# A change to a kernel

A Trainium2 kernel in raw Bass. Each change is traced through the code before it is run; then its result is given, and at the end why.

## The inputs

From the reference program:

~~~python
D_MODEL = 1024
BATCH = 1
SEQ = 512
DEPTH = 2
N_MIXERS = 2
PLE_DIM = 256
ATT_HEADS = 16
ATT_HEAD_DIM = 64
ATT_WIDTH = ATT_HEADS * ATT_HEAD_DIM
QUERY_BLOCK = 128
REC_HEADS = 8
REC_KEY_DIM = 128
REC_VAL_DIM = 128
REC_WIDTH = REC_HEADS * REC_KEY_DIM
REC_VWIDTH = REC_HEADS * REC_VAL_DIM
CHUNK = 64
N_ATT_LAYERS = (DEPTH + 1) // 2
N_REC_LAYERS = DEPTH // 2
EPS = 1e-6
DEPTH_2 = 1
GRID_W = 64
F32 = jnp.float32
HY_WIDTH = D_MODEL // 4
NA_HEAD_DIM = 64
NA_WIDTH = D_MODEL // 2
NA_HEADS = NA_WIDTH // NA_HEAD_DIM
POOL_WIDTH = D_MODEL // 4
POOL_WINDOWS = (2, 4, 8, 16)
POOL_GROUPS = len(POOL_WINDOWS)
POOL_GROUP_DIM = POOL_WIDTH // POOL_GROUPS
IN_WIDTH = 3 * HY_WIDTH + 3 * NA_WIDTH + POOL_WIDTH
SHORT_CONV = 3
FILTER_EMB = 33
FILTER_BANDS = (FILTER_EMB - 1) // 2
FILTER_HIDDEN = 64
DECAY_FAST = 0.3
DECAY_SLOW = 1.5
DECAY_TARGET = 1e-2
NA_KH_MAX = 8
NA_KW = 16
N_EXPERTS = 16
EC_CAPACITY = 2
EXPERT_FF = 2 * D_MODEL
_drawn_inputs = setup_inputs
def setup_inputs(seed=0):
    out = dict(first_inputs(seed))
    for name, value in second_inputs(seed + 1).items():
        if name != "x":
            out[name + "_2"] = value
    return out
def setup_inputs(seed=0):
    import zlib
    import numpy as np
    out = dict(_drawn_inputs(seed))
    spreads = {}
    factors = {'norm1_g_2': 3.758,
     'hy_short_b_2': 5.734,
     'hy_f_b1_2': 7.269,
     'hy_f_b2_2': 6.978,
     'hy_f_freq_2': 8.0,
     'na_rpb_2': 8.0,
     'mix_norm_g_2': 5.281,
     'norm2_g_2': 6.831,
     'final_g_2': 2.952}
    for name, (base, spread) in spreads.items():
        noise = np.random.default_rng([zlib.crc32(name.encode()), seed]).standard_normal(out[name].shape)
        drawn = base * np.exp(spread * noise) if base else spread * noise
        out[name] = __import__('jax').numpy.asarray(drawn.astype(out[name].dtype))
    for name, factor in factors.items():
        out[name] = (out[name] * factor).astype(out[name].dtype)
    return out
~~~

## The kernel

This version passes the check below. Parts that the changes do not touch are left out, as marked.

~~~python
from contextlib import ExitStack
import numpy as np
import concourse.bass as bass
from concourse import mybir
F32 = mybir.dt.float32
I32 = mybir.dt.int32
ALU = mybir.AluOpType
ACT = mybir.ActivationFunctionType
AX = mybir.AxisListType.X
P = 128
T = 512
TT = T // P
# ... lines 13 to 20 left out
RPB_ROWS, RPB_COLS = 15, 31
NE = 16
CAP = 64
FF = 2048
PAIRS = NE // 2
# ... lines 26 to 32 left out
def constants():
    ident = np.eye(P, dtype=np.float32)
    causal = np.zeros((P, T), np.float32)
    r = np.arange(P)
    causal[:, T - P:] = np.where(r[None, :] > r[:, None], NEG, 0.0)
# ... lines 38 to 40 left out
    def window(first_query, first_key, keys):
        query, key = first_query + col[:, None], first_key + np.arange(keys)[None, :]
        start = np.clip(query - 8, 0, GW - 16)
        return np.where((key >= start) & (key < start + 16), 0.0, NEG).astype(np.float32)
    window = np.concatenate([window(16, 8, 32), window(0, 0, 24), window(48, 40, 24)], axis=1)
    slots = np.broadcast_to(np.arange(1, CAP + 1, dtype=np.float32), (P, CAP))
    slot = (np.arange(P) % CAP + 1).astype(np.float32)[:, None]
    table = np.concatenate([ident, causal, reset, window, slots, slot], axis=1)
    masks = np.zeros((P, LEVELS, 2, P // 2), np.int32)
    for level in range(LEVELS):
        half = 1 << level
# ... lines 52 to 78 left out
class Ledger:
    def __init__(self, jobs, banks, by_act, by_dve):
        self.jobs, self.banks = jobs, banks
# ... lines 82 to 89 left out
    def bank(self, name):
        return self.banks[self.index[name] % len(self.banks)]
    def nth(self, name):
        return self.index[name] + 1
    def drained(self, name):
        return self.drain_sem[self.reader[name]], self.rank[name]
    def reused(self, name):
        return self.index[name] >= len(self.banks)
    def freed(self, name):
        return self.drained(self.jobs[self.index[name] - len(self.banks)][0])
# ... lines 100 to 121 left out
def psum_jobs():
    def rows(name, first, second):
        yield (*name, 0), first
        yield (*name, 1), second
    def pre(n, i):
        yield from rows(("u", n, i), "dve", "dve")
# ... lines 128 to 141 left out
    def tail(layer, middle=()):
        def turned(i):
            yield from rows(("h", layer, i), "act", "dve")
        def ple(i):
            yield from rows(("ple", layer, i), "dve", "dve")
        for p in (1, 2, 6, 5, 3, 7):
            yield from row_joint("out", layer, p)
        out, gate = list(row_joint("out", layer, 4)), list(row_joint("gate", layer, 2))
# ... lines 150 to 185 left out
        for part in "abcd":
# ... lines 187 to 237 left out
        for part in "bcd":
# ... lines 239 to 244 left out
        for part in range(2):
# ... lines 246 to 249 left out
        for part in range(2):
# ... lines 251 to 270 left out
    yield from rows(("u", 3, 0), "dve", "act")
# ... lines 272 to 274 left out
    yield ("spread", 0), "act"
    yield from rows(("u", 3, 1), "dve", "act")
    yield from out2(2, 1)
    yield ("router", 1), "dve"
    yield ("out2", 3, 0, 0), "dve"
    yield from rows(("u", 3, 2), "dve", "act")
    for g in (2, 1):
        yield ("out2", 3, 0, g), "dve"
    yield ("spread", 1), "act"
    yield ("router", 2), "dve"
    for g in (0, 2):
        yield ("out2", 3, 1, g), "dve"
    yield ("spread", 2), "act"
    yield ("out2", 3, 1, 1), "dve"
    yield from rows(("u", 3, 3), "dve", "act")
# ... lines 290 to 298 stand in the diff
SLAB_NUMBER = {name: n for n, name in enumerate(EXPERT_SLABS)}
FREED_EARLY = {}
for _kind, _e, _r in EXPERT_SLABS:
    if (_kind == "up" and _r < 6 and _r % 2 == 1) or (_kind == "down" and _r < 3):
        FREED_EARLY[_kind, _e, _r] = len(FREED_EARLY) + 1
def moe_jobs():
    def gathered(q):
        for half in range(2):
            yield ("xs", q, half), "dve"
        yield ("affs", q), "dve"
    def added(q, halves=(0, 1)):
        for i in range(TT):
            for half in halves:
                yield ("add", q, i, half), "dve"
    yield ("xs", 0, 0), "dve"
    yield ("xs", 0, 1), "dve"
    yield ("affs", 0), "dve"
# ... lines 316 to 335 stand in the diff
def two_blocks(nc, a, out):
    ctx = ExitStack()
    with ctx:
        def sb(name, cols, dt=F32, rows=P):
            return ctx.enter_context(nc.sbuf_tensor(name, [rows, cols], dt))
        def sem(name):
            return ctx.enter_context(nc.semaphore(name))
        arena = sb("arena", 49152)
        def cut(off, *dims, rows=P):
            n = int(np.prod(dims))
            v = arena[0:rows, off:off + n]
            if len(dims) == 2:
                return v.rearrange("p (a b) -> p a b", a=dims[0])
            if len(dims) == 3:
                return v.rearrange("p (a b c) -> p a b c", a=dims[0], b=dims[1])
            return v
        H = cut(0, TT, D)
# ... lines 353 to 361 left out
        logf0 = [cut(46080 + T * n, T, rows=AH) for n in range(3)] + [cut(48640, T, rows=AH)]
# ... lines 363 to 388 left out
        zc, fwout = cut(39936, T, rows=33), cut(40448, T, rows=64)
        sine_x, sine_r, sine_1, sine_2 = [cut(off, T, rows=64) for off in (40960, 41472, 41984, 39936)]
# ... lines 391 to 397 left out
        cols_first = [cut(at, 2, 256) for at in (36864, 37376, 37888, 38400, 37888, 45584, 36096, 35584)]
        cols_u = [[cut(at, 256) for at in ats] for ats in
                  [(36352, 36608, 32272)] * 5 + [(46096, 46352, 46608)] + [(34816, 35072, 35328)] * 2]
        q2 = [cut(36864 + 1024 * n, T) for n in range(2)]
        k2 = [cut(37376 + 1024 * n, T) for n in range(2)]
        raw2 = cut(38912, NH, 256)
        odd_sum = [cut(31760 + 256 * n, 256) for n in range(2)]
        zrow, tmp2 = cut(40960, TT, 256), cut(41984, TT, 256)
        tmpA, tmpB = cut(41984, T), cut(42496, T)
        praw, psum_t, pdiff, invc = cut(43008, 2, T), cut(44032, T + 16), cut(44560, 2, T), cut(45584, 2, T)
        bias2 = [43008, 43008 + 640]
        strip_at, strip_w, strip_key, strip_bias = (0, 192, 448, 704), (192, 256, 256, 192), (0, 64, 192, 320), (256, 0, 0, 448)
        prob2 = [16384, 16384 + 896]
        pt2 = [18176, 18176 + 1024]
        mixT2 = cut(8192, KT, T)
# ... lines 413 to 424 stand in the diff
        yrow, ohT = cut(47616, D), cut(48640, T)
# ... lines 426 to 432 stand in the diff
        slot_of = tab[:, P + 2 * T + WIN + CAP:P + 2 * T + WIN + CAP + 1]
        cols = sb("cols", 93)
        pscale = cols[:, 91:93]
        gain_rows = cols[:, 83:91]
        gain_u = [cols[:, 0:8], cols[:, 8:16], cols[:, 16:24], cols[:, 24:32]]
        gain_mix = cols[:, 32:40]
        hyw = [cols[:, 40 + 6 * n:46 + 6 * n] for n in range(4)]
        skip = cols[:, 64:66]
        lb0, lb1 = cols[:, 66:74], cols[:, 74:82]
        rgain = cols[:, 82:83]
        small = sb("small", 352)
        ss, rstd = small[:, 0:12], small[:, 12:24]
        mx = small[:, 24:32]
        mx_last = small[:, 200:208]
        nmx = small[:, 32:40]
# ... lines 448 to 457 left out
        affs = [small[:, 267:271], small[:, 348:352]]
        tile_ss, tile_mean, tile_rstd, tile_tmp = [small[:, c:c + 12] for c in (272, 160, 172, 184)]
        ranks = sb("ranks", 56)
        counts, place_of = ranks[:, 0:48].rearrange("p (e i n) -> p e i n", e=2, i=TT), ranks[:, 48:56]
        wfl = sb("wfl", KT * AH)
        w_small = wfl[:, :].rearrange("p (k n) -> p k n", k=KT)
        bf = sb("bf", 1)
        fpar = sb("fpar", 3)
        row = sb("row", D)
        poolw = sb("poolw", 2 * P)
        fw = sb("fw", 64 + 64)
        banks = [ctx.enter_context(nc.psum_tensor(f"bank{n}", [P, T], F32)) for n in range(8)]
        filled, by_act, by_dve = sem("filled"), sem("drained_act"), sem("drained_dve")
        led = Ledger(list(psum_jobs()), banks, by_act, by_dve)
        nth, drained = led.nth, led.drained
# ... lines 473 to 481 left out
        def slab(name, src, kt, n, at, after, follows=None):
# ... lines 483 to 492 left out
        def half_slabs(tag, w, places, after, c0=0, follows=None):
            for s in range(2):
                slab((*tag, s), w_cols(w, c0 + 512 * s, 512), KT, 512, places[s], after[s],
# ... lines 496 to 577 left out
        moe_filled, moe_act, moe_dve = sem("moe_filled"), sem("moe_drained_act"), sem("moe_drained_dve")
        moe = Ledger(list(moe_jobs()), banks[4:4 + MOE_BANKS], moe_act, moe_dve)
        ff_filled, sil_ready, h_ready2 = sem("gate_up_filled"), sem("silu_ready"), sem("hidden_ready")
# ... lines 581 to 628 left out
        def _(sp):
# ... lines 630 to 632 left out
            for name, (src, kt, n, at, after, loaded) in slabs.items():
# ... lines 634 to 637 left out
                if name == ("bias",):
                    sp.wait_ge(scratch_written, 32 * NH)
                    for group in range(16):
                        half, r = divmod(group, 8)
                        rows = bass.AP(a["bias_rows"].tensor, 8 * 32 * RPB_ROWS * half + 32 * r,
                                       [[32 * RPB_ROWS, 8], [16 * 32 * RPB_ROWS, NH], [1, 256]])
                        sp.dma_start(raw2[8 * group:8 * group + 8, :, :], rows).then_inc(loaded, 16)
                    continue
# ... lines 646 to 651 left out
            def expert_slab(n):
                kind, e, r = EXPERT_SLABS[n]
                if kind == "up" and e == 0:
                    runs = (1 + (r < 4), FF // (1 + (r < 4)))
                    return (runs[0], 2, runs[1]), [first_rows(tag, r).rearrange("p (b n) -> p b n", b=runs[0]) for tag in ("w_gate_2", "w_up_2")]
                if kind == "up":
# ... lines 658 to 664 left out
            def slab_free(n):
                kind, e, r = EXPERT_SLABS[n]
                if n < LOOSE:
                    sp.wait_ge(w_read, n + 5)
                elif kind == "up" and r < 6:
                    sp.wait_ge(w_read, FREED_EARLY[kind, e, r | 1] + 8)
                elif kind == "up":
                    sp.wait_ge(ff_filled, 4 * e + 4)
                elif r < 3:
                    sp.wait_ge(w_read, FREED_EARLY[kind, e, r] + 8)
                else:
                    sp.wait_ge(moe_filled, moe.nth(("y", e)))
            for n in (0, 1, 2, 3, 7, 4, 5, 6, *range(WRING, len(EXPERT_SLABS))):
# ... lines 678 to 703 left out
                elif n < WRING + 4:
                    rows = shape[0] // 2
                    for half in range(2):
                        if n >= WRING:
                            sp.wait_ge(w_read, 2 * (n - WRING) + half + 1)
                        sp.dma_start(dst[:, rows * half:rows * half + rows, :], src[:, rows * half:rows * half + rows, :]
# ... lines 710 to 723 left out
        def _(pool):
# ... lines 725 to 745 left out
            pool.dma_start(tab[:, P:], a["table"][:, P:]).then_inc(tab_loaded, 16)
# ... lines 747 to 888 left out
            for n in range(2):
                for rows, at in ((slice(64, P), 768), (slice(0, 64), 896)):
                    pool.memset(cut(pt2[n] + at, P)[rows, :], 0.0).then_inc(edges_zeroed, 1)
# ... lines 892 to 918 left out
        def _(pe):
# ... lines 920 to 923 left out
            def tile_transposes(tag, i, src):
                for half in range(2):
                    bank = job_bank((*tag, i, half))
                    for k in range(4):
                        c = P * (4 * half + k)
                        mm = pe.transpose(bank[:, P * k:P * k + P], src[:, c:c + P], ident)
# ... lines 930 to 1105 left out
            def pair_scores0(m):
                for i in range(TT):
                    for n in range(2):
                        r = slice(AD * n, AD * n + AD)
# ... lines 1110 to 1112 left out
            def head_transposes(h):
                pe.wait_ge(probs_scaled, h + 1)
                for j in range(TT):
                    bank = job_bank(("pt0", h, j))
                    for i in range(j, TT):
                        mm = pe.transpose(bank[:, P * (i - j):P * (i - j) + P],
                                          cut(prob0[h % 2] + tri[i] + P * j, P), ident)
# ... lines 1120 to 1177 left out
            def head_turned(h):
                pe.wait_ge(head_scaled, h + 1)
                bank = job_bank(("t1", h))
                for c in range(TT):
                    mm = pe.transpose(bank[:, P * c:P * c + P], onorm[:, c, :], ident)
# ... lines 1183 to 1186 left out
            for h in range(RH):
# ... lines 1188 to 1203 left out
                for c in range(TT - 1):
                    mm = pe.transpose(bank[:, P * c:P * c + P], kd1[:, P * c:P * c + P], ident)
# ... lines 1206 to 1257 left out
            def pair_scores(m):
                pe.wait_ge(*drained(("cols", EARLY + m, "d")))
                for b in range(2):
                    both = [job_bank(("s2", 2 * m + n, b)) for n in range(2)]
                    for at, strip in ((0, 2 * b), (strip_w[2 * b], 2 * b + 1)):
                        w, key = strip_w[strip], strip_key[strip]
                        for n in range(2):
                            r = slice(AD * n, AD * n + AD)
# ... lines 1266 to 1269 left out
            def pair_transposes(m):
                for n in range(2):
# ... lines 1272 to 1275 left out
                    for at, s, c in ((0, 0, 64), (128, 1, 0), (256, 1, 128), (384, 2, 0)):
                        mm = pe.transpose(bank[:, at:at + P], strips[s][:, c:c + P], ident)
                    mm.then_inc(filled, 1)
                    bank = job_bank(("pt2", h, 1))
                    pe.transpose(bank[:, 0:P], strips[2][:, 128:256], ident)
                    pe.transpose(bank[:, P:2 * P], strips[3][:, 0:P], ident)
                    pe.transpose(bank[0:64, 2 * P:3 * P], strips[0][:, 0:64], ident)
                    pe.transpose(bank[0:64, 3 * P:4 * P], strips[3][:, 128:192], ident).then_inc(filled, 1)
# ... lines 1284 to 1316 left out
            for i in range(TT):
                bank = job_bank(("zt", i))
                for m in range(2):
                    mm = pe.transpose(bank[:, P * m:P * m + P], hy[:, 2 + m, 256 * (i // 2) + i % 2:256 * (i // 2) + 256:2], ident)
# ... lines 1321 to 1326 left out
            for m in range(1, NH // 2 + 1):
# ... lines 1328 to 1330 left out
                else:
# ... lines 1332 to 1337 left out
                    for n in range(2):
                        bank = job_bank(("conv", n))
                        inverse = [need_slab(pe, ("inverse", part)) for part in range(2)]
                        for odd in range(2):
                            c = slice(256 * odd, 256 * odd + 256)
# ... lines 1343 to 1388 left out
            def spread_affinities(i):
                bank = job_bank(("spread", i))
                pe.wait_ge(rt_out, i + 1)
                for e in range(2):
                    mm = pe.transpose(bank[:, P * e:P * e + P], aff[:, NE * i + e:NE * i + e + 1].broadcast_to([P, P]), ident)
                mm.then_inc(filled, 1)
            def clock_held(count):
                for n in range(count):
                    pe.matmul(led.bank(("out2", 3, 1, 2))[:, 0:256], ident, poolw[:, 0:256], start=True, stop=True)
# ... lines 1398 to 1424 left out
            for i in range(TT):
                mm = pe.transpose(bank[0:NE, P * i:P * i + P], aff[:, NE * i:NE * i + NE], ident)
# ... lines 1427 to 1434 left out
            def moe_bank(name):
                if moe.reused(name):
                    pe.wait_ge(*moe.freed(name))
                return moe.bank(name)
            def gather_blocks(name, first, count):
                rows = H if name[1] < 2 else hn
                if name[1] == 2:
                    pe.wait_ge(rows_kept, 1)
                bank = moe_bank(name)
                for k in range(count):
                    kq, odd = divmod(first + k, 2)
                    for i in range(TT):
                        mm = pe.matmul(bank[:, P * k:P * k + P], rows[:, i, 256 * kq + odd:256 * kq + 256:2], ohp[:, i, :],
                                       start=(i == 0), stop=(i == TT - 1))
                mm.then_inc(moe_filled, 1)
            def gather_affinities(q):
                bank = moe_bank(("affs", q))
                for n in range(2):
                    e = 2 * q + n
                    for i in range(TT):
                        for part in range(2):
                            mm = pe.matmul(bank[64 * part:64 * part + 64, 2 * n:2 * n + 2], ohp[:, i, CAP * n:CAP * n + CAP],
                                           small[:, 96 + NE * i + e:177 + i:80 - (NE - 1) * i - e], start=(i == 0), stop=(i == TT - 1))
                mm.then_inc(moe_filled, 1)
            def gather(q):
                pe.wait_ge(picks_ready, q + 1)
                gather_blocks(("xs", q, 0), 0, 4)
                gather_blocks(("xs", q, 1), 4, 4)
                gather_affinities(q)
            def scatter(q, halves=(0, 1), tiles=range(TT)):
                pe.wait_ge(*moe.drained(("y", NE - 1, halves[0]) if q == PAIRS - 1 else ("y", 2 * q + 1)))
                pe.wait_ge(*moe.drained(("where", q)))
                for i in tiles:
                    for half in halves:
                        bank = moe_bank(("add", q, i, half))
                        pe.matmul(bank[:, :], ohT[:, P * i:P * i + P], yrow[:, 512 * half:512 * half + 512], start=True, stop=True
                                  ).then_inc(moe_filled, 1)
            def slots_turned():
                bank = moe_bank(("slot",))
                pe.wait_ge(loop_ready, 1)
                for i in range(TT):
                    mm = pe.transpose(bank[:, NE * i:NE * i + NE], posT[:, P * i:P * i + P], ident[0:NE, 0:NE])
                mm.then_inc(moe_filled, 1)
            def where_first():
                bank = moe_bank(("where", 0))
                for i in range(TT):
                    for n in range(2):
                        at = TT * n + i
                        mm = pe.matmul(bank[64 * n:64 * n + 64, P * i:P * i + P], place_of[:, at:at + 1].broadcast_to([P, 64]), ident,
                                       start=True, stop=True)
                mm.then_inc(moe_filled, 1)
            def where(q):
                bank = moe_bank(("where", q))
                for n in range(2):
                    e = 2 * q + n
# ... lines 1490 to 1499 stand in the diff
                    else:
# ... lines 1501 to 1507 stand in the diff
                        mm.then_inc(w_read, 1)
                mm.then_inc(moe_filled, 1)
            pe.wait_ge(picks_ready, 1)
            gather_blocks(("xs", 0, 0), 0, 2)
            pe.wait_ge(*moe.drained(("xs", 0, 0)))
            for k in range(KT):
                if k == LOOSE:
                    pe.wait_ge(last_loaded[0], 48)
                else:
                    wgu = expert_weights(SLAB_NUMBER["up", 0, k], 1 + (k < 4), 2, FF // (1 + (k < 4)))
                if k == 2:
                    gather_blocks(("xs", 0, 1), 2, 2)
                    gather_affinities(0)
                    pe.wait_ge(*moe.drained(("xs", 0, 1)))
                if k == 3:
# ... lines 1523 to 1527 left out
                for f in range(4):
                    for part in range(2):
# ... lines 1530 to 1532 left out
                        else:
                            w = wgu[:, f // 2, part, 512 * (f % 2):512 * (f % 2) + 512] if k < 4 else wgu[:, 0, part, 512 * f:512 * f + 512]
                        mm = pe.matmul(banks[f][64 * part:64 * part + 64, :], xs[0][:, k, 0:CAP], w, start=(k == 0), stop=(k == KT - 1))
                    if k == KT - 1:
                        mm.then_inc(ff_filled, 1)
                    elif f == 3 or (f == 1 and k < 4):
                        mm.then_inc(w_read, 1)
            for e in range(NE):
                xe = xs[(e // 2) % 2]
                if e and e % 2 == 0:
                    pe.wait_ge(*moe.drained(("xs", e // 2, 1)))
                for kq in range(4 if e else 0):
                    wg = expert_weights(SLAB_NUMBER["up", e, 2 * kq], 2, FF)
                    wu = expert_weights(SLAB_NUMBER["up", e, 2 * kq + 1], 2, FF)
                    for kk in range(2):
                        k = 2 * kq + kk
# ... lines 1549 to 1555 stand in the diff
                                mm.then_inc(ff_filled, 1)
                    if kq < 3:
# ... lines 1558 to 1595 stand in the diff
                scatter(PAIRS - 1, (half,))
        @block.scalar
        def _(act):
            junk_free = []
            def y_squares(layer, i):
                for ready in junk_free:
                    act.wait_ge(*ready)
                act.wait_ge(*drained(("out", layer, 3, i) if i < 2 else ("out", layer, 4, i - 2)))
                act.activation(junk, y[layer][:, i, :], ACT.Square, scale=1.0 / 32.0, accum_out=tile_ss[:, 2 * i:2 * i + 1]
                               ).then_inc(y_squared, 1)
                junk_free[:] = [(y_squared, 4 * layer + i + 1)]
            h_total = [0]
            def h_squares(i, ready, dst=junk):
                act.wait_ge(*ready)
                if dst is row_junk and i:
                    act.wait_ge(h_squared, h_total[0])
# ... lines 1612 to 1614 left out
                act.activation(dst, H[:, i, :], ACT.Square, scale=1.0 / 32.0,
# ... lines 1616 to 1619 left out
            def copy(dst, name, src=None, scale=1.0, func=ACT.Identity):
                act.wait_ge(filled, nth(name))
                bank = led.bank(name)
                act.activation(dst, bank[:, :] if src is None else src(bank), func, scale=scale).then_inc(by_act, 1)
# ... lines 1624 to 1627 left out
            def joint_first(tag, j):
                n = JOINTS.index((tag, j))
                act.wait_ge(filled, nth((tag, j, "a")))
                act.activation(first_c[n % 2], led.bank((tag, j, "a"))[:, 0:256], ACT.Identity).then_inc(first_copied, 1)
            def joint_gate(j):
                act.wait_ge(*drained(("g0", j, "d")))
                for slot in range(2):
                    ins = act.activation(g0[slot], g0[slot], ACT.Silu)
# ... lines 1636 to 1644 left out
            def tail(layer):
                rows = y[layer]
                def gates(i):
                    act.wait_ge(*drained(("gate", layer, 3, i) if i < 2 else ("gate", layer, 7, i - 2)))
                    act.activation(rows[:, i, :], rows[:, i, :], ACT.Sigmoid).then_inc(gates_ready, 1)
                done = lambda i: (h_done, 4 * layer + i + 1)
                for t in range(2):
                    copy(rows[:, t, 512:D], ("out", layer, 1, t))
# ... lines 1653 to 1658 left out
                for t in range(2):
                    copy(rows[:, t, 512:D], ("gate", layer, 1, t))
                for i in range(2):
                    transposed(("h", layer), 2 + i, hT2)
                for t in range(2):
                    copy(rows[:, 2 + t, 0:512], ("gate", layer, 4, t))
# ... lines 1665 to 1672 left out
            act.dma_start(tab[:, 0:P], a["table"][:, 0:P]).then_inc(const_loaded, 16)
# ... lines 1674 to 1679 left out
            act.activation(logf0[2], led.bank(("forget",))[64:64 + AH, :], ACT.Identity).then_inc(forget_logs, 1)
# ... lines 1681 to 1684 left out
            for m in range(KT + 1):
                if m >= 1:
                    for n in range(2):
                        softmax_exp(2 * m - 2 + n, [cut(prob0[n] + tri[i], P * (i + 1)) for i in range(TT)])
                    if ("g0", (m - 1) // 2) not in JOINTS:
                        copy(g0[(m - 1) % 2], ("g0s", m - 1), func=ACT.Silu)
# ... lines 1691 to 1705 left out
            act.activation(tile_1r, UT[:, :, P:2 * P][:, :, ::-1], ACT.Identity).then_inc(tile_reversed, 1)
# ... lines 1707 to 1709 left out
            act.activation(tile_3r, UT[:, 4:8, 3 * P:4 * P][:, :, ::-1], ACT.Identity).then_inc(tile_reversed, 1)
# ... lines 1711 to 1714 left out
            act.activation(lw[2], lw[0], ACT.Sigmoid, scale=-1.0).then_inc(lb_act, 1)
            def forget_in(h):
# ... lines 1717 to 1723 left out
                act.activation(other1, bank[:, :], ACT.Sigmoid, scale=-1.0).then_inc(by_act, 1)
            def forget_rows(h):
# ... lines 1726 to 1731 left out
                act.activation(k1[h % 2], other1, ACT.Identity, scale=rest)
                act.activation(k1r[h % 2], other1.rearrange("p (c t) -> p c t", c=TT)[:, 1::2, ::-1], ACT.Identity, scale=rest
                               ).then_inc(f_act, 1)
                act.activation(logf1[h % 2], logf1[h % 2], ACT.Ln, bias=lw[3][:, h:h + 1], scale=rest).then_inc(f_act, 1)
            def level_exps(h):
                act.wait_ge(expo_in, h + 1)
                left, right = expo[h % 2][:, 0], expo[h % 2][:, 1]
                act.activation(left, left, ACT.Exp, scale=-1.0)
# ... lines 1740 to 1757 left out
            def late_gate(h):
                if h >= 3:
                    act.wait_ge(head_gated, h - 2)
                copy(gate1, ("g1", h), func=ACT.Silu)
# ... lines 1762 to 1769 left out
            for h in range(2):
                copy(mixT[1][:, h, :], ("g1", h), func=ACT.Silu)
# ... lines 1772 to 1803 left out
            def odd_half(n):
# ... lines 1805 to 1807 left out
                act.activation(odd_sum[n % 2], led.bank(SPECTRA[n])[:, 256:512], ACT.Identity).then_inc(first_copied, 1)
# ... lines 1809 to 1811 left out
            act.activation(raw2, raw2, ACT.Identity, scale=AD ** 0.5).then_inc(bias_scaled, 1)
# ... lines 1813 to 1820 left out
            for m in range(1, NH // 2 + 1):
# ... lines 1822 to 1825 left out
                else:
                    for n in range(2):
                        act.wait_ge(filled, nth(("pooled", n)))
                        act.activation(sq_pool[:, n, :], led.bank(("pooled", n))[:, :], ACT.Square, scale=pscale[:, n:n + 1]
# ... lines 1830 to 1832 left out
                if m == NH // 2:
                    for n in range(2):
                        act.wait_ge(yh_ready, n + 1)
                        act.activation(mixT2[:, n, :], hy[:, n, 0:T], ACT.Identity, scale=gain_mix[:, n:n + 1]).then_inc(mix_scaled, 1)
# ... lines 1837 to 1867 left out
            copy(affT, ("aff",), src=lambda b: b[0:NE, :])
            def weighted(e):
                if e >= 2 and e % 2 == 0:
                    act.wait_ge(moe_filled, moe.nth(("add", e // 2 - 1, TT - 1, 1)))
                act.wait_ge(moe_filled, moe.nth(("y", e)))
                act.wait_ge(*moe.drained(("affs", e // 2)))
                slots = slice(64 * (e % 2), 64 * (e % 2) + 64)
                for half in range(2):
                    part = slice(64 * half, 64 * half + 64)
                    ins = act.activation(yrow[slots, 512 * half:512 * half + 512], moe.bank(("y", e))[part, :], ACT.Identity,
                                         scale=affs[(e // 2) % 2][part, 2 * (e % 2):2 * (e % 2) + 1])
                ins.then_inc(moe_act, 1)
            for e in range(NE):
                act.wait_ge(*moe.drained(("affs", e // 2)))
                for f in range(4):
# ... lines 1883 to 1900 stand in the diff
                for c in range(2):
                    part, at = slice(64 * c, 64 * c + 64), 512 * half + 256 * c
                    ins = act.activation(yrow[64:P, at:at + 256], moe.bank(("y", NE - 1, half))[part, 0:256], ACT.Identity,
                                         scale=affs[(PAIRS - 1) % 2][part, 2:3])
                ins.then_inc(moe_act, 1)
                for i in range(TT):
                    act.wait_ge(*moe.drained(("add", PAIRS - 1, i, half)))
                    if half or i:
                        act.wait_ge(last_squared, TT * half + i)
                    act.activation(last_junk, H[:, i, 512 * half:512 * half + 512], ACT.Square, scale=1.0 / 32.0,
                                   accum_out=tile_ss[:, 2 * i + half:2 * i + half + 1]).then_inc(last_squared, 1)
            act.wait_ge(final_in, 1)
            for i in (2, 3):
                act.wait_ge(rows_gained, TT + i + 1)
                act.activation(rows_out[:, i, :], rows_out[:, i, :], ACT.Identity, scale=tile_rstd[:, i:i + 1]).then_inc(last_scaled, 1)
        @block.vector
        def _(dve):
# ... lines 1918 to 1945 left out
            def transposed(tag, i, half, dst, gain, strips=False):
                name = (*tag, i, half)
                k = slice(4 * half, 4 * half + 4)
# ... lines 1949 to 1965 left out
            def joint_rows(tag, j, put):
                n = JOINTS.index((tag, j))
                late, early = slice(256, 512), slice(0, 256)
# ... lines 1969 to 1995 left out
            def pair_shifted(m):
# ... lines 1997 to 2001 left out
                for i in range(TT):
                    own = slice(P * i, P * i + P)
# ... lines 2004 to 2027 left out
            def i1_rows():
# ... lines 2029 to 2050 left out
                lo, hi = slice(0, 512), slice(512, 1024)
# ... lines 2052 to 2090 left out
                    ins = dve.tensor_tensor(t4 if tag == "gate" else lo[:, 4:8, :], lo[:, 4:8, :], t2, ALU.subtract)
# ... lines 2092 to 2110 left out
            def column_rows(i):
                dve.wait_ge(*drained(("u", 2, i, 1)))
                t1, t2, t3, t4 = [t.rearrange("p k (s r) -> p k s r", s=8)[:, :, :, 16 * (i - 2):16 * (i - 1)] for t in cols_t]
                rows = lambda k, i: UT[:, 4 * k:4 * k + 4, :].rearrange("p k (s r) -> p k s r", s=8)[:, :, :, 16 * i:16 * i + 16]
                b11, b12, b21, b22 = rows(0, i - 2), rows(0, i), rows(1, i - 2), rows(1, i)
# ... lines 2116 to 2146 left out
            def tail(layer, xT, gain, mix_ready, middle=None, strips=False):
                rows_, lo, hi = y[layer], slice(0, 512), slice(512, D)
# ... lines 2149 to 2218 left out
                def ple(i):
                    g = rows_[:, i, :]
                    dve.wait_ge(gates_ready, 3 + 4 * layer + i + 1)
                    for half in range(2):
                        c = slice(512 * half, 512 * half + 512)
# ... lines 2224 to 2228 left out
                def rows(i):
# ... lines 2230 to 2283 left out
                rows(0)
                gate_product(7, 0)
                rows(1)
# ... lines 2287 to 2293 left out
                rows(2)
                rows(3)
# ... lines 2296 to 2414 left out
            def head_scores(h):
# ... lines 2416 to 2420 left out
                for odd, same in enumerate((ident, ident[:, ::-1])):
# ... lines 2422 to 2557 left out
            for g, w in enumerate((2, 4, 8, 16)):
                m, r0 = g // 2, 64 * (g % 2)
                rr = slice(r0, r0 + 64)
# ... lines 2561 to 2592 left out
            def unfolded(n, dst):
                tag, j, part = SPECTRA[n]
                even, odd, c = led.bank(SPECTRA[n])[:, 0:256], odd_sum[n % 2], slice(256 * part, 256 * part + 256)
# ... lines 2596 to 2601 left out
            def spectrum_product(j, part):
                rows = slice(j, 4, 2)
                zr, zi, hr, hi = [x[:, rows, c:c + 256] for x in (fh, hs) for c in (0, 256)]
# ... lines 2605 to 2615 left out
            def spectrum_folded():
                lower, upper = slice(0, 2), slice(2, 4)
# ... lines 2618 to 2680 left out
            def out_rows(i, half, groups=(0, 2, 1)):
                c = slice(512 * half, 512 * half + 512)
# ... lines 2683 to 2742 left out
            step(dve.memset(scratchT, 1.0))
# ... lines 2744 to 2783 left out
            def first_picks():
                dve.tensor_tensor(ohp.rearrange("p i (e s) -> p i e s", e=2),
                                  place_of.rearrange("p (e i) -> p i e", e=2)[:, :, :, None].broadcast_to([P, TT, 2, CAP]),
                                  slots[:, None, None, :].broadcast_to([P, TT, 2, CAP]), ALU.is_equal
                                  ).then_inc(picks_ready, 1)
            def other_places():
                dve.wait_ge(*drained(("aff",)))
                for r in range(CAP // 8):
                    step(dve.max(top8, affT))
                    step(dve.match_replace(affT, top8, affT, -1.0))
                step(dve.tensor_scalar(selT, affT, 0.0, None, ALU.is_lt))
                step(dve.tensor_tensor_scan(posT, scratchT, selT, 0.0, ALU.mult, ALU.add))
                dve.tensor_tensor(posT, posT, selT, ALU.mult).then_inc(loop_ready, 1)
                dve.wait_ge(moe_filled, moe.nth(("slot",)))
                dve.tensor_copy(pos, moe.bank(("slot",))[:, 0:64]).then_inc(moe_dve, 1)
                dve.wait_ge(*moe.drained(("slot",)))
            def picks(q):
                dve.tensor_tensor(ohp.rearrange("p i (e s) -> p i e s", e=2),
                                  posv[:, :, 2 * q:2 * q + 2][:, :, :, None].broadcast_to([P, TT, 2, CAP]),
                                  slots[:, None, None, :].broadcast_to([P, TT, 2, CAP]), ALU.is_equal
                                  ).then_inc(picks_ready, 1)
            def gathered_blocks(name, first, count):
                dve.wait_ge(moe_filled, moe.nth(name))
# ... lines 2807 to 2811 left out
            def slot_affinities(q):
                if q >= 2:
                    dve.wait_ge(*moe.drained(("y", 2 * q - 3)))
                dve.wait_ge(moe_filled, moe.nth(("affs", q)))
                dve.tensor_copy(affs[q % 2], moe.bank(("affs", q))[:, 0:4]).then_inc(moe_dve, 1)
            def gathered(q):
                gathered_blocks(("xs", q, 0), 0, 4)
                gathered_blocks(("xs", q, 1), 4, 4)
                slot_affinities(q)
                if q + 1 < PAIRS:
                    picks(q + 1)
            def add_rows(q, i, half):
                dve.wait_ge(moe_filled, moe.nth(("add", q, i, half)))
                c = slice(512 * half, 512 * half + 512)
                dve.tensor_tensor(H[:, i, c], H[:, i, c], moe.bank(("add", q, i, half))[:, :], ALU.add).then_inc(moe_dve, 1)
            def place(q):
                dve.wait_ge(moe_filled, moe.nth(("where", q)))
                dve.tensor_scalar(ohT, moe.bank(("where", q))[:, :], slot_of, None, ALU.is_equal).then_inc(moe_dve, 1)
# ... lines 2830 to 2832 left out
            slot_affinities(0)
            gathered_blocks(("xs", 0, 2), 4, 4)
            other_places()
            picks(1)
            def keep_rows():
                dve.wait_ge(moe_filled, moe.nth(("y", 1)))
                for i in range(TT):
                    ins = dve.tensor_copy(hn[:, i, :], H[:, i, :])
                ins.then_inc(rows_kept, 1)
            for e in range(NE):
                dve.wait_ge(*moe.drained(("affs", e // 2)))
                if e == 2:
                    dve.wait_ge(rows_kept, 1)
                if e == NE - 2:
                    for i in range(TT):
# ... lines 2848 to 2863 stand in the diff
                if e == 1:
                    place(0)
                    keep_rows()
            dve.wait_ge(dma_row, 48)
            def gained(i, half):
                c = slice(512 * half, 512 * half + 512)
                dve.wait_ge(*moe.drained(("add", PAIRS - 1, i, half)))
                dve.tensor_tensor(rows_out[:, i, c], H[:, i, c], row[:, c], ALU.mult).then_inc(rows_gained, 1)
            for i in range(TT):
                add_rows(PAIRS - 1, i, 0)
                gained(i, 0)
            for i in range(TT):
                add_rows(PAIRS - 1, i, 1)
            gained(0, 1)
            dve.wait_ge(last_squared, 2 * TT)
# ... lines 2879 to 2894 left out
def kernel(**inputs):
# ... lines 2896 to 2921 left out
    for name, x in arrays.items():
        given[f"in_{name}"] = np.ascontiguousarray(x)
        a[name] = nc.dram_tensor(f"in_{name}", x.shape, mybir.dt.from_np(x.dtype), kind="ExternalInput").ap()
    a["forget_rows"] = nc.dram_tensor("forget_rows", (AH, T), F32, kind="Internal").ap()
    a["bias_rows"] = nc.dram_tensor("bias_rows", (NH, 2, 8, 32 * RPB_ROWS), F32, kind="Internal").ap()
    out = nc.dram_tensor("out", (T, D), F32, kind="ExternalOutput").ap()
# ... lines 2928 to 2930 left out
~~~

## The check

Each version is built for the chip and then run in the instruction-level simulator with its race detector on. The run must end, and the outputs must be finite and agree with the reference within bounds. A version can fail by a data race, a semaphore race, a deadlock, NaN or inf, wrong values, a read of memory that it has not written, or a refusal by the build. The simulator fills memory that was never written with NaN and refuses most reads of bytes that still belong to an earlier tile.

## Change 1, to the kernel above

~~~diff
--- before.py
+++ after.py
@@ -290,9 +290,7 @@
     yield ("router", 3), "dve"
     yield ("spread", 3), "dve"
     yield ("aff",), "act"
-LAST = NE - 2
-EXPERT_ORDER = [(kind, e) for e in range(LAST) for kind in ("up", "down")]
-EXPERT_ORDER += [(kind, e) for kind in ("up", "down") for e in range(LAST, NE)]
+EXPERT_ORDER = [(kind, 2 * q + n) for q in range(PAIRS) for kind in ("up", "down") for n in range(2)]
 LOOSE = 6
 EXPERT_SLABS = [(kind, e, r) for kind, e in EXPERT_ORDER for r in range(8 if kind == "up" else 4)
                 if (kind, e, r) not in (("up", 0, LOOSE), ("down", 1, 3))]
@@ -316,20 +314,18 @@
     yield ("xs", 0, 2), "dve"
     yield ("slot",), "dve"
     for q in range(PAIRS):
-        for e in (2 * q, 2 * q + 1):
-            if e % 2 == 0:
-                if q >= 1:
-                    yield from added(q - 1)
-                    yield ("where", q), "dve"
-            if e % 2 == 1 and q + 1 < PAIRS:
-                yield from gathered(q + 1)
-            if e == 1:
-                yield ("where", 0), "dve"
-            for b in range(4):
-                yield ("hT", e, b), "act"
-            if e < LAST:
-                yield ("y", e), "act"
-    yield ("y", NE - 2), "act"
+        if q >= 1:
+            yield from added(q - 1)
+            yield ("where", q), "dve"
+        if q + 1 < PAIRS:
+            yield from gathered(q + 1)
+        if q == 0:
+            yield ("where", 0), "dve"
+        for b in range(4):
+            yield ("hT", q, b), "act"
+        yield ("y", 2 * q), "act"
+        if q < PAIRS - 1:
+            yield ("y", 2 * q + 1), "act"
     for half in range(2):
         yield ("y", NE - 1, half), "act"
         yield from added(PAIRS - 1, (half,))
@@ -413,12 +409,12 @@
         sq_hy, sq_pool, sq_na = cut(40960, 2, T), cut(45584, 2, T), cut(47104, NH // 2, T)
         hn = cut(32768, TT, D)
         loose_down, row_junk = cut(32768, 4, D), cut(45056, D)
-        affT, scratchT, selT, posT = [cut(off, T, rows=NE) for off in (47616, 48640, 45568, 45056)]
+        affT, scratchT, selT = [cut(off, T, rows=NE) for off in (47616, 48640, 45568)]
+        posT = sb("places", T, rows=NE)[:, :]
         spread, compared, compared_wide, not_after = cut(40960, 2, T), cut(48128, T), cut(47232, 384), cut(47104, P)
         loose = [cut(41984, FF), cut(44032, 1024), cut(46080, 1024)]
         wring = [12288, 4096, 28672, 16384, 24576, 20480, 8192, 36864]
         xs = [cut(40960 + 1024 * n, KT, P) for n in range(2)]
-        hT = [cut(41984 if e == NE - 1 else 43008, 16, CAP) for e in range(NE)]
         sil = [cut(44032 + 512 * n, 512) for n in range(2)]
         hrow = cut(45056, 4, 512)
         ohp = cut(47104, TT, P)
@@ -426,7 +422,7 @@
         rows_out, last_junk = cut(32768, TT, D), cut(44032, 512)
         WIN = 80
         tab = sb("tab", P + T + T + WIN + CAP + 1)
-        hT[NE - 2] = tab[:, P:P + 1024].rearrange("p (a b) -> p a b", a=16)
+        hT = [tab[:, P + T * b:P + T * b + T].rearrange("p (a b) -> p a b", a=4) for b in range(2)] + [cut(43008 + T * b, 4, P) for b in range(2)]
         ident, causal, reset = tab[:, 0:P], tab[:, P:P + T], tab[:, P + T:P + 2 * T]
         tile_T = tab[:, P:P + D].rearrange("p (k t) -> p k t", k=KT)
         window, slots = tab[:, P + 2 * T:P + 2 * T + WIN], tab[:, P + 2 * T + WIN:P + 2 * T + WIN + CAP]
@@ -1490,10 +1486,12 @@
                     mm = pe.matmul(bank[64 * n:64 * n + 64, :], ident[0:NE, e:e + 1].broadcast_to([NE, 64]), posT,
                                    start=True, stop=True)
                 mm.then_inc(moe_filled, 1)
+            def hidden(e):
+                return slice(CAP, P) if e % 2 == 0 else slice(0, CAP)
             def down(e):
                 bank = moe_bank(("y", e))
                 for b in range(4):
-                    pe.wait_ge(*moe.drained(("hT", e, b)))
+                    pe.wait_ge(*moe.drained(("hT", e // 2, b)))
                     if (e, b) == (1, 3):
                         pe.wait_ge(down_loaded, 16)
                         wd = loose_down
@@ -1501,7 +1499,7 @@
                         wd = expert_weights(SLAB_NUMBER["down", e, b], 4, D)
                     for j in range(4):
                         for half in range(2):
-                            mm = pe.matmul(bank[64 * half:64 * half + 64, :], hT[e][:, 4 * b + j, :],
+                            mm = pe.matmul(bank[64 * half:64 * half + 64, :], hT[b][:, j, hidden(e)],
                                            wd[:, j, 512 * half:512 * half + 512],
                                            start=(b == 0 and j == 0), stop=(b == 3 and j == 3))
                     if b < 3:
@@ -1549,7 +1547,7 @@
                         for f in range(4):
                             if e >= 1 and k == 0:
                                 pe.wait_ge(h_ready2, 4 * (e - 1) + f + 1)
-                            for part, w in ((0, wg), (1, wu)):
+                            for part, w in ((e % 2, wg), (1 - e % 2, wu)):
                                 mm = pe.matmul(banks[f][64 * part:64 * part + 64, :], xe[:, k, CAP * (e % 2):CAP * (e % 2) + CAP],
                                                w[:, kk, 512 * f:512 * f + 512], start=(k == 0), stop=(k == KT - 1))
                             if k == KT - 1:
@@ -1558,38 +1556,39 @@
                         mm.then_inc(w_read, 1)
                     if e == NE - 2:
                         scatter(PAIRS - 2, tiles=(kq,))
+                q = e // 2
                 if e % 2 == 0:
-                    q = e // 2
-                    if 1 <= q < PAIRS - 1:
-                        scatter(q - 1)
-                    if q >= 1:
-                        where(q)
-                if e % 2 == 1 and e < NE - 1:
-                    gather(e // 2 + 1)
-                if e == 1:
+                    continue
+                if 1 <= q < PAIRS - 1:
+                    scatter(q - 1)
+                if q >= 1:
+                    where(q)
+                if q + 1 < PAIRS:
+                    gather(q + 1)
+                if q == 0:
                     where_first()
                 for b in range(4):
                     pe.wait_ge(h_ready2, 4 * e + b + 1)
-                    bank = moe_bank(("hT", e, b))
+                    bank = moe_bank(("hT", q, b))
                     for j in range(4):
-                        mm = pe.transpose(bank[:, CAP * j:CAP * j + CAP], hrow[64:P, b, j::4], ident[64:P, 64:P])
+                        mm = pe.transpose(bank[:, P * j:P * j + P], hrow[:, b, j::4], ident)
                     mm.then_inc(moe_filled, 1)
-                if e < LAST:
-                    down(e)
-            down(NE - 2)
+                down(2 * q)
+                if q < PAIRS - 1:
+                    down(2 * q + 1)
             for half in range(2):
                 bank = moe_bank(("y", NE - 1, half))
                 for b in range(4):
                     part, late = divmod(b, 2)
                     slab_ = 2 * half + part
-                    pe.wait_ge(*moe.drained(("hT", NE - 1, b)))
+                    pe.wait_ge(*moe.drained(("hT", PAIRS - 1, b)))
                     if late:
                         pe.wait_ge(last_loaded[slab_], 64 if slab_ == 0 else 16)
                     else:
                         wd = expert_weights(len(EXPERT_SLABS) - 4 + slab_, 8, 512)
                     for j in range(4):
                         for c in range(2):
-                            mm = pe.matmul(bank[64 * c:64 * c + 64, 0:256], hT[NE - 1][:, 4 * b + j, :],
+                            mm = pe.matmul(bank[64 * c:64 * c + 64, 0:256], hT[b][:, j, hidden(NE - 1)],
                                            wd[:, 4 * late + j, 256 * c:256 * c + 256],
                                            start=(b == 0 and j == 0), stop=(b == 3 and j == 3))
                 mm.then_inc(moe_filled, 1)
@@ -1883,18 +1882,20 @@
                     act.wait_ge(ff_filled, 4 * e + f + 1)
                     if e or f >= 2:
                         act.wait_ge(h_ready2, 4 * e + f - 1)
-                    act.activation(sil[f % 2][64:P, :], banks[f][0:64, :], ACT.Silu,
-                                   scale=affs[(e // 2) % 2][0:64, 2 * (e % 2) + 1:2 * (e % 2) + 2]).then_inc(sil_ready, 1)
+                    gate, up = (slice(0, 64), slice(64, P)) if e % 2 == 0 else (slice(64, P), slice(0, 64))
+                    act.activation(sil[f % 2][up, :], banks[f][gate, :], ACT.Silu,
+                                   scale=affs[(e // 2) % 2][gate, 2 * (e % 2) + 1:2 * (e % 2) + 2]).then_inc(sil_ready, 1)
+                if e % 2 == 0:
+                    continue
+                q = e // 2
                 for b in range(4):
-                    if b == 0 and 1 <= e < LAST:
-                        act.wait_ge(moe_filled, moe.nth(("y", e - 1)))
-                    act.wait_ge(moe_filled, moe.nth(("hT", e, b)))
-                    bank = moe.bank(("hT", e, b))
-                    act.activation(hT[e][:, 4 * b:4 * b + 4, :], bank[:, 0:256].rearrange("p (j s) -> p j s", j=4), ACT.Identity
-                                   ).then_inc(moe_act, 1)
-                if e < LAST:
-                    weighted(e)
-            weighted(NE - 2)
+                    if b == 0 and q >= 1:
+                        act.wait_ge(moe_filled, moe.nth(("y", 2 * q - 1)))
+                    act.wait_ge(moe_filled, moe.nth(("hT", q, b)))
+                    act.activation(hT[b], moe.bank(("hT", q, b))[:, :].rearrange("p (j s) -> p j s", j=4), ACT.Identity).then_inc(moe_act, 1)
+                weighted(2 * q)
+                if q < PAIRS - 1:
+                    weighted(2 * q + 1)
             act.wait_ge(*moe.drained(("affs", PAIRS - 1)))
             for half in range(2):
                 act.wait_ge(moe_filled, moe.nth(("y", NE - 1, half)))
@@ -2848,16 +2849,18 @@
                         for half in range(2):
                             add_rows(PAIRS - 2, i, half)
                 for f in range(4):
-                    if e >= 2 and e % 2 == 0 and e < NE - 2:
+                    if e >= 2 and e % 2 == 0 and f == 0:
+                        dve.wait_ge(moe_filled, moe.nth(("hT", e // 2 - 1, 3)))
+                    dve.wait_ge(sil_ready, 4 * e + f + 1)
+                    up = slice(64, P) if e % 2 == 0 else slice(0, 64)
+                    dve.scalar_tensor_tensor(hrow[up, f, :], banks[f][up, :],
+                                             affs[(e // 2) % 2][up, 2 * (e % 2) + 1:2 * (e % 2) + 2],
+                                             sil[f % 2][up, :], ALU.mult, ALU.mult).then_inc(h_ready2, 1)
+                if e % 2 == 1 and 2 < e < NE - 2:
+                    for i in range(TT):
                         for half in range(2):
-                            add_rows(e // 2 - 1, f, half)
-                    if e >= 1 and f == 0:
-                        dve.wait_ge(moe_filled, moe.nth(("hT", e - 1, 3)))
-                    dve.wait_ge(sil_ready, 4 * e + f + 1)
-                    dve.scalar_tensor_tensor(hrow[64:P, f, :], banks[f][64:P, :],
-                                             affs[(e // 2) % 2][64:P, 2 * (e % 2) + 1:2 * (e % 2) + 2],
-                                             sil[f % 2][64:P, :], ALU.mult, ALU.mult).then_inc(h_ready2, 1)
-                if e % 2 == 0 and 0 < e:
+                            add_rows(e // 2 - 1, i, half)
+                if e % 2 == 1 and 2 < e:
                     place(e // 2)
                 if e % 2 == 1 and e < NE - 1:
                     gathered(e // 2 + 1)
~~~

### Trace

1. Hunks in order.
 - EXPERT_ORDER becomes up 2q, up 2q+1, down 2q, down 2q+1; this renumbers SLAB_NUMBER and FREED_EARLY.
 - moe_jobs: the hT jobs go per pair, and the scatter/where/gather jobs of a pair all stand before hT.
 - posT moves to a new tensor "places". hT becomes four [P,4,128] pieces, two in tab columns P..P+1024 and two at arena 43008 and 43520.
 - PE down reads `hT[b][:, j, hidden(e)]`. Odd experts swap the gate and up halves of banks[f]. The part of the PE loop after its kq loop works on odd e only. Transposes are full height.
 - ACT: half selection, pair copies, two weighted calls. DVE: half selection, the hT wait, and the places of add_rows and place.

2. Slab order against w_read. Expert 0 increments twice for k=0..3 (8), then once for k=4,5,6 (11). FREED_EARLY gives up0 r=1,3,5 the values 1,2,3, so 3+8=11. Up 1 gives 12,13,14 at kq=0,1,2; down 0 gives 15..17; down 1 gives 18..20, its b=0..2 being in the table although r=3 is absent. PE issues up0, up1, down0, down1, up2, the same order. The tail up14, up15, down14, down15 is as before, and the total stays 190, so `len(EXPERT_SLABS) - 4 + slab_` still names the down15 slabs.

3. Ring start. Slab 7 is now up1 r0 instead of down0 r0, and slabs 8..11 are up1 r1..r4. The half loads take `shape[0] // 2` rows: 1 row of FF=2048 or 2 rows of D=1024, both 2048 floats. The first half of slabs 0..3 is `f // 2 == 0`, freed by the increment at f=1, so the waits 2(n-8)+half+1 fit. Slab 15 (down0 r0) waits for w_read 12, which up1 kq=0 gives. Slab 14 waits for ff_filled 4. Slab 26 waits for y0 filled, since slab 18 is down0 r3; PE reaches y0 with slabs up to 18 only. No cycle. Lines 678 to 703, which may treat single slabs apart, are left out.

4. Space. arena 196608, tab 1297*4=5188, cols 372, small 1408, ranks 224, wfl 512, bf 4, fpar 12, row 4096, poolw 1024, fw 512: 209960 bytes. "places" adds 2048: 212008. The Trainium skill's SBUF page gives about 208 KiB usable. That leaves about 800 bytes, enough even for padding of each tensor to 32 bytes. A further `sb` in an unseen line would matter; none is printed.

5. Why posT had to move: hrow is 45056..47104 and now uses rows 0..63 too. The old posT at 45056 rows 0..15 would be overwritten at e=1 while where(q) reads it up to q=7. The new tensor is written by the scan and product in other_places before `loop_ready`, which PE awaits in slots_turned. selT at 45568 is last read before loop_ready, and DVE waits for the slot job after that, long before hrow at e=1. loose[2] at 46080 is read at k=6 of expert 0, before any ff_filled.

6. First write of hT. hT[0] and hT[1] overlie causal, reset and tile_T. The former kernel wrote there only for expert 14; now it happens at pair 0. Does a reader remain? ACT waits for `("hT", 0, 0)` filled, a PE job after the entire attention and router work; PE matmuls complete in program order, and that job in turn waited on h_ready2 8 from DVE. Earlier PE and DVE accesses are thereby finished. slots and slot_of, still used by picks and place, begin at P+2T+80, outside P..P+1024. hT[2], hT[3] fill 43008..44032, past xs[1]'s end at 43008, over loose[0], which is already consumed.

7. Reuse of hT. At q=1 ACT waits for y1 filled before b=0; at q=7, y13 filled. Those are the last down jobs of the preceding pair, so no PE read of hT is open.

8. Half swap, e=1. PE puts wg in part 1 and wu in part 0. ACT reads rows 64..127 as gate and writes sil rows 0..63, scale from affs rows 64..127. DVE multiplies banks[f] rows 0..63, affs rows 0..63 and sil rows 0..63 into hrow rows 0..63. gather_affinities fills both halves of the bank, so both affs halves are valid. Even e keeps the old layout, matching expert 0's first loop. The start flags act on separate quadrants. Only one DVE input is PSUM, the others SBUF from the same quadrant. The next expert's k=0 waits for h_ready2 4(e-1)+f+1, so PE never meets either reader in the bank.

9. Transpose index. `hrow[:, b, j::4]` is [128,128]; its output takes columns 128j..128j+127, 512 fp32 = one bank. Columns 0..63 are rows 0..63 (odd expert), 64..127 the even one. hidden(even)=64..128, hidden(odd)=0..64. Correct, and row 512b+4p+j still meets wd[:, j]. The last expert reads hidden(15)=0..64 with wd index 4*late+j, as before.

10. hrow overwrite. DVE at e=2, f=0 waits for ("hT",0,3); at e=14, for ("hT",6,3). Odd e writes follow in the same queue after that wait, so their rows are free as well. PE transposes wait for h_ready2 4e+b+1 with e odd, which covers the even expert's values.

11. Job order and banks, taking four MoE banks. q=0: xs10, xs11, affs1, where0, hT00..03, y0, y1. DVE does gathered(1), place(0), keep_rows: same order. hT03 needs where0 drained; place(0) needs no later PE job. keep_rows waits for y1, and nothing before y1 waits for rows_kept. q=1: DVE at e=3 does the h products, add_rows(0) with i outer and half inner, place(1), gathered(2); the jobs are added(0), where1, gathered(2). PE scatter(0), where(1), gather(2) matches. Adds need hT02, hT03, y0, y1 drained: ACT did them at e=1.
 slot_affinities(2) waits for y1 drained, already due. hT13 waits for affs2 drained, also reachable.

12. End. PE scatters pair 6 by tiles in e=14's kq loop; DVE adds them before its e=14 products, and ACT has drained y13 at e=13. e=15 then has where(7), hT7, y14, y15 halves; place(7) at DVE e=15. add(7,2,0) wants y14's bank, drained by weighted(14), which waits for add(6,3,1) filled. It closes without a cycle.

13. Other shared buffers. yrow: weighted(2q) waits for add(q-1,3,1) filled, and weighted(2q+1) follows on ACT. ohT: place(q) waits for where(q), issued after scatter(q-1)'s matmuls in PE order. H: gather(1) is filled before add_rows(0), and gather(2) onward reads hn after rows_kept. loose_down is read in down(1), and keep_rows writes over it after y1. xs[0] for pair 2 is written after sil_ready of e=3, when experts 0 and 1 are done; lines 2807 to 2811 are unseen.

14. Weighing: no printed line yields a fault. The riskiest new access is the pair-0 write of hT[0] into tab, closed by `act.wait_ge(moe_filled, moe.nth(("hT", q, b)))`; next are SBUF space, with about 800 bytes to spare, and the unseen loading lines for slab 7. The forecast is a pass.

Verdict before the run: it passes the check (chance of passing: 83 in 100).

### Result

The version passed the check. It also gave the right result on a Trainium2 chip.

## Why change 1 passed

A near version failed with a data race:

~~~text
RaceCondition: Single-core race (core 0)
WRITE(arena) without proper synchronization with prior op READ(arena) which is PE instruction #4309, but this WRITE is only synchronized with PE instructions through #4301.
Prior Instruction I-7210 :  PE Matmult out=[dt.float32@bank7_set+32768:[[512, 64], [1, 512]]] in=[dt.float32@arena_set+45056:[[49152, 16], [1, 512]], dt.float32@tab_set+15:[[1297, 16], [0, 64]]] start_tensor_calc=True stop_tensor_calc=True tile_size=(32, 64) tile_position=(0, 64)  update:S[moe_filled]++1
[cut]
~~~

From that version to this one:

~~~diff
--- before.py
+++ after.py
@@ -410,5 +410,6 @@
         hn = cut(32768, TT, D)
         loose_down, row_junk = cut(32768, 4, D), cut(45056, D)
-        affT, scratchT, selT, posT = [cut(off, T, rows=NE) for off in (47616, 48640, 45568, 45056)]
+        affT, scratchT, selT = [cut(off, T, rows=NE) for off in (47616, 48640, 45568)]
+        posT = sb("places", T, rows=NE)[:, :]
         spread, compared, compared_wide, not_after = cut(40960, 2, T), cut(48128, T), cut(47232, 384), cut(47104, P)
         loose = [cut(41984, FF), cut(44032, 1024), cut(46080, 1024)]
~~~

`posT` could most easily have broken. DVE now writes `hrow[up, f, :]` with `up = slice(0, 64)` for odd experts. `hrow` starts at 45056, where the near version kept `posT` on partitions 0 to 15, and `where(q)` reads `posT` up to pair 7. The passing kernel wrote only `hrow[64:P, f, :]`, so disjoint partitions protected the table. Here `posT = sb("places", T, rows=NE)[:, :]` keeps it apart.

The message fits the last pair. `arena_set+45056` over 16 partitions is the old `posT`; `tab_set+15` and `tile_position=(0, 64)` give expert 15, the second matmul of `where(7)`. The writer is not named; likely it is DVE's f=0 product of expert 15, ordered only behind that tile's `ff_filled`. Six up matmuls for f=1..3 and two of `where(7)` follow, and 4301+8=4309.

In pairs 1 to 6, `scatter(q - 1)` stands before `where(q)`, and its banks need adds that DVE makes after the products. There the read would be ordered, but behind the overwrite, so it would get wrong places.

The deciding rule comes from the code and the message: a write must be ordered after every earlier read of the same bytes.

The trace in hindsight. The forecast was right. Step 5 decided it: `hrow` now uses partitions 0 to 63, and the old `posT` would be overwritten while `where(q)` still reads it. It did not separate the racing last pair from the ordered overwrites before it.

Step 6 is false in "that job in turn waited on h_ready2 8": job `("hT", 0, 0)` waits for 4*1+0+1=5. Its closing survives, since 5 still follows the whole attention and router work.

Steps 3 and 13 leaned on left-out loading and `gathered_blocks` lines, step 4 on there being no unseen tensor, and step 11 on four MoE banks, whose constant is not printed. The build and the two passes settle the space and loading doubts for this version.

To carry over. When an edit widens a buffer's writes to partitions it left alone before, list every table sharing those columns on the new partitions, and follow its readers to the last iteration, where intervening work that ordered them may be missing.
